# A change to a kernel

A Trainium2 kernel in raw Bass. Each change is traced through the code before it is run; then its result is given, and at the end why.

## The inputs

From the reference program:

~~~python
D_MODEL = 1024
BATCH = 1
SEQ = 512
DEPTH = 2
D_MLSTM = D_MODEL
N_MLSTM_HEADS = 4
MLSTM_HEAD_DIM = D_MLSTM // N_MLSTM_HEADS
D_CONV = D_MODEL
N_CONV_GROUPS = 8
D_MIX = D_MLSTM + D_CONV
D_IN_PROJ = 2 * D_MLSTM + 2 * D_CONV
MLSTM_CONV_K = 4
CONFORMER_CONV_K = 31
CHUNK = 128
D_FF = 4 * D_MODEL
N_ADA = 6
EPS = 1e-6
DEPTH_2 = 1
HEAD_DIM = 64
A_HEADS = 8
A_KV_HEADS = 2
IDX_HEADS = 8
IDX_DIM = 64
TOPK_MAX = 256
B_HEADS = 8
B_KV_HEADS = 2
WINDOW = 128
Q_BLOCK = 128
D_FF_2 = 4 * D_MODEL
ROPE_THETA = 10000.0
RMS_EPS = 1e-6
LN_EPS = 1e-6
A_Q = A_HEADS * HEAD_DIM
A_KV = A_KV_HEADS * HEAD_DIM
IDX_Q = IDX_HEADS * IDX_DIM
B_Q = B_HEADS * HEAD_DIM
B_KV = B_KV_HEADS * HEAD_DIM
SPLIT_SIZES = (A_Q, A_KV, A_KV, IDX_Q, IDX_DIM, IDX_HEADS, B_Q, B_KV, B_KV, D_MODEL, D_MODEL)
D_IN = sum(SPLIT_SIZES)
_drawn_inputs = setup_inputs
def setup_inputs(seed=0):
    out = dict(first_inputs(seed))
    for name, value in second_inputs(seed + 1).items():
        if name != "x":
            out[name + "_2"] = value
    return out
def setup_inputs(seed=0):
    import zlib
    import numpy as np
    out = dict(_drawn_inputs(seed))
    spreads = {}
    factors = {'b_conv_m': 4.332,
     'g_mh': 3.299,
     'b_dw': 3.629,
     'b_cn': 6.398,
     'attn_norm_w_2': 5.682,
     'idx_k_norm_w_2': 8.0,
     'idx_k_norm_b_2': 8.0,
     'sinks_2': 33.28,
     'mlp_norm_w_2': 3.331,
     'final_norm_w_2': 8.011}
    for name, (base, spread) in spreads.items():
        noise = np.random.default_rng([zlib.crc32(name.encode()), seed]).standard_normal(out[name].shape)
        drawn = base * np.exp(spread * noise) if base else spread * noise
        out[name] = __import__('jax').numpy.asarray(drawn.astype(out[name].dtype))
    for name, factor in factors.items():
        out[name] = (out[name] * factor).astype(out[name].dtype)
    return out
~~~

## The kernel

This version passes the check below. Parts that the changes do not touch are left out, as marked.

~~~python
from contextlib import ExitStack
import numpy as np
import concourse.bass as bass
from concourse import mybir
ALU = mybir.AluOpType
ACT = mybir.ActivationFunctionType
F32 = mybir.dt.float32
F32R = mybir.dt.float32r
P = 128
T = 512
D = 1024
NT = D // P
LAYERS = 2
HEADS = 4
BLK = T // P
# ... lines 16 to 35 left out
ADA_FIRST, ADA_GLU, ADA_UNITS, ADA_GROUP = 4, 8, 12, 3
# ... lines 37 to 40 left out
    def __init__(self, sem, layer=0, group=0):
        self.sem, self.layer, self.group = sem, layer, group
class Place:
    def __init__(self, layer=0, group=None):
        self.layer, self.group = layer, group
    def value(self, signal, n):
        v = n
        if signal.layer:
            v = self.layer * signal.layer + v
        if signal.group and self.group is not None:
            v = self.group * signal.group + v
        return v
class Steps:
    def __init__(self, eng, sem):
        self.eng, self.sem, self.n, self.loops, self.began = eng, sem, 0, [], []
# ... lines 56 to 59 left out
    def wait(self, n=None):
        v = self.n if n is None else n
        for register, per in self.loops:
            v = register * per + v
        self.eng.wait_ge(self.sem, v)
# ... lines 65 to 169 left out
def program(nc, w, out):
    ctx = ExitStack()
    with ctx:
# ... lines 173 to 180 left out
        SA, SB_, SC, SD = 0, SLOT, 2 * SLOT, 3 * SLOT
        SE = SD + NT * AROW
        SF = SE + NT * XROW
        SG, SH = SF + SLOT, SF + 2 * SLOT
# ... lines 185 to 208 left out
        mod = [sb(f"mod{l}", [P, 48]) for l in range(LAYERS)]
# ... lines 210 to 225 left out
        PM = [ps(f"side{i}") for i in range(4)]
        rb = PM[2][:]
        x_rows = region_f[:, SA:SA + BLK * D].rearrange("p (s d) -> p s d", s=BLK)
        c_rows = va[0:NT, 0, 0:P]
# ... lines 230 to 238 left out
        FIRST_RAW = [SG, SC, SD, SE]
        vtok = region_f[:, SF:SF + BLK * D].rearrange("p (s c) -> p s c", s=BLK)
# ... lines 241 to 267 left out
        out_rows = region_f[:, SC:SC + BLK * D].rearrange("p (s d) -> p s d", s=BLK)
# ... lines 269 to 287 left out
        x_loaded = Signal(sem("x_loaded"))
        c_loaded = Signal(sem("c_loaded"))
        first_loaded = [Signal(sem(f"first_ada_loaded{k}")) for k in range(ADA_FIRST)]
# ... lines 291 to 298 left out
        ada_cols = Signal(sem("ada_columns"), 0, ADA_GROUP)
# ... lines 300 to 303 left out
        r_ready = Signal(sem("rstd_ready"), 4)
        x_ready = Signal(sem("x_ready"), 16)
# ... lines 306 to 336 left out
        root_ready = Signal(sem("root_ready"), 4)
        r_small = Signal(sem("token_rstd_ready"), 4)
# ... lines 339 to 402 left out
        dve_sem = sem("vector_steps")
# ... lines 404 to 414 left out
        def square(m, t):
            return tile(SH if m == 1 else SF, t)
        def wait(eng, place, signal, n):
            eng.wait_ge(signal.sem, place.value(signal, n))
        def settled(eng):
            eng.sem_inc(passed, 1)
        def wait_loaded(eng, place, i):
            wait(eng, place, loaded[chunk_slot(i)], 16 * (i // RING + 1))
        def wait_used(eng, place, plan, i):
            counted = plan.used[i + 1] if i >= 0 else 2 * (i + 1)
            wait(eng, place, done, USED_FIRST + counted)
        def wait_done(eng, place, plan, o):
            wait(eng, place, done, USED_FIRST + plan.tile[o])
        def wait_taken(eng, place, o):
            wait(eng, place, taken[o % 4], o // 4 + 2)
        def wait_bank(eng, place, o):
            wait(eng, place, taken[o % 4], o // 4 + 1)
        def bank(o):
            return PB[o % 4]
        block = ctx.enter_context(nc.Block())
        @block.sync
        def _(sp):
            place = Place()
            def rows_of(ap):
                return ap.rearrange("(k p) c -> p k c", p=P)
            def load(plan, i, src, dst=None):
                wait_used(sp, place, plan, i - RING)
                settled(sp)
                slot = ring_f[:, chunk_slot(i), :, :]
                sp.dma_start(slot if dst is None else dst(slot), src).then_inc(loaded[chunk_slot(i)].sem, 16)
            def load_pair(plan, i, matrix, row, col, between=None):
                for kh in range(2):
                    load(plan, i + kh, rows_of(matrix(row + kh * KC * P, col)))
                    if kh == 0 and between is not None:
                        between()
            def load_ada(layer, columns, k, slot=SG):
                for b in range(2):
                    wait(sp, place, (ada_used, ada_summed)[b], k + 1)
                    settled(sp)
                    src = w["w_ada"][layer, b * 4 * P:(b + 1) * 4 * P, columns]
                    sp.dma_start(ada_raw(slot, b), rows_of(src)).then_inc(ada_loaded[b].sem, 16)
            def unit_cols(unit):
                return slice(unit * T, (unit + 1) * T)
            def load_group(plan, i0, first, second, g, k_ada=None):
                def group_ada(n):
                    if k_ada is not None:
                        load_ada(1, bass.ds(g * (ADA_GROUP * T) + n * T, T), k_ada + n)
                for p in range(4):
                    load_pair(plan, i0 + 2 * p, lambda r, c: first(r, c), 0, g * D + p * CW)
                    if p == 1:
                        group_ada(0)
                for p in range(4):
                    load_pair(plan, i0 + 8 + 2 * p, lambda r, c: second(r, c), g * D, p * CW,
# ... lines 468 to 480 stand in the diff
                           ("g_pre_mlp", V_GPREF), ("g_post_mlp", V_GPOSTF), ("b_conv_m", V_BCM),
                           ("g_mh", V_GMH), ("b_dw", V_BDW), ("g_cn", V_GCN), ("b_cn", V_BCN)]
                def param(dst, src):
                    sp.dma_start(dst, src).then_inc(params_loaded.sem, 16)
                def load_params():
                    for name, at in vectors:
                        src = w[name][l].rearrange("(t p) -> t p", p=P)
                        param(rows[at:at + src.shape[0], 0, :], src)
                    param(rows[0:32, 1, :], w["w_conv_m"][l].rearrange("k (t p) -> (k t) p", p=P))
                    for r, k0, k1, at in ((1, 0, 12, 32), (2, 12, 28, 0), (3, 28, CONV_C, 0)):
                        param(rows[at:at + (k1 - k0) * NT, r, :],
                              w["w_dw"][l, k0:k1].rearrange("k (t p) -> (k t) p", p=P))
                    param(bgate, w["b_gates"][l].rearrange("(g a) -> g a", a=1))
# ... lines 494 to 504 stand in the diff
                    if l == 0:
                        load_ada(l, unit_cols(ADA_FIRST + p), ADA_FIRST + p)
                for p in range(4):
                    load_pair(LAYER, I_XM + 2 * p, w_in, 0, p * CW)
                for i0, name in ((I_V, "w_v"), (I_Q, "w_q"), (I_K, "w_k")):
                    for c in range(2):
                        load(LAYER, i0 + c, w[name][l, 2 * c:2 * c + 2].rearrange("h (k p) e -> p (h k) e", p=P))
                for c, (r0, r1) in enumerate(((0, 2048), (2048, 3072))):
                    n = (r1 - r0) // T
                    load(LAYER, I_GATE + c,
                         w["w_gates"][l, r0:r1, :].rearrange("(a p h) g -> p a (h g)", p=P, h=HEADS),
                         lambda slot: gate_weights(slot, n))
                for p in range(4):
                    load_pair(LAYER, I_Z + 2 * p, w_in, 0, D + p * CW)
                def w_out(r, c):
                    return w["w_out"][l, r:r + KC * P, c:c + CW]
                for p in range(4):
                    load_pair(LAYER, I_OUT + 2 * p, w_out, D, p * CW)
                for p in range(4):
                    load_pair(LAYER, I_OUT + 8 + 2 * p, w_out, 0, p * CW)
                    if l == 0:
                        if p == 0:
                            wait(sp, place, head_done, 3 * HEADS)
                        load_ada(l, unit_cols(ADA_GLU + p), ADA_GLU + p, SB_)
                with sp.Fori(0, FF) as g:
                    place = Place(l, g)
                    load_group(LAYER, I_FF,
                               lambda r, c: w["w_ff1"][l, r:r + KC * P, bass.ds(c, CW)],
                               lambda r, c: w["w_ff2"][l, bass.ds(r, KC * P), c:c + CW],
                               g, ADA_UNITS if l == 0 else None)
                place = Place(l)
            place = Place(LAYERS)
            def w_in_2(n):
                def rows(r, c):
                    return w["w_in_2"][0, r:r + KC * P, c:c + n]
                return rows
            for p, (col, n) in enumerate(PROJ):
                if n == CW:
                    load_pair(SECOND, 2 * p, w_in_2(n), 0, col)
                else:
                    for kh in range(2):
                        load(SECOND, 2 * p + kh, rows_of(w_in_2(n)(kh * KC * P, col)), lambda slot: slot[:, :, 0:n])
                if p == 1:
                    for r, name in enumerate(("attn_norm_w_2", "mlp_norm_w_2", "final_norm_w_2")):
                        src = w[name][0] if r < 2 else w[name]
                        sp.dma_start(rows_2[r * NT:(r + 1) * NT, :],
                                     src.rearrange("(t p) -> t p", p=P)).then_inc(params_2.sem, 16)
                    sp.dma_start(idx_gain, w["idx_k_norm_w_2"][0].rearrange("(g a) -> g a", a=1)).then_inc(params_2.sem, 16)
                    sp.dma_start(idx_move, w["idx_k_norm_b_2"][0].rearrange("(g a) -> g a", a=1)).then_inc(params_2.sem, 16)
                    sp.dma_start(sink_row, w["sinks_2"]).then_inc(params_2.sem, 16)
                    for q in range(4):
                        sp.dma_start(C4[q * 32:(q + 1) * 32, :], w["rope_cos"][:, :]).then_inc(rope_loaded.sem, 16)
                        sp.dma_start(S4[q * 32:(q + 1) * 32, :], w["rope_sin"][:, :]).then_inc(rope_loaded.sem, 16)
# ... lines 558 to 562 left out
            with sp.Fori(0, FF) as g:
                place = Place(LAYERS, g)
# ... lines 565 to 567 left out
            for half in range(2):
                for e in range(2):
                    sp.wait_ge(out_ready[e].sem, 2 * (half + 1))
                sp.dma_start(out[0, :, half * T:(half + 1) * T].rearrange("(s p) d -> p s d", p=P),
                             out_rows[:, :, half * T:(half + 1) * T]).then_inc(stored, 16)
            sp.wait_ge(stored, 32)
        @block.gpsimd
        def _(pool):
# ... lines 576 to 601 left out
            def sum_squares(place, m, chain):
                for t in range(1, NT - 1):
                    wait(pool, place, sq_ready, 8 * m + t + 1)
                    if t > 1:
                        wait(pool, place, sq_sums, (NT - 2) * chain + t - 1)
# ... lines 607 to 620 left out
            for l in range(LAYERS):
                place = Place(l)
# ... lines 623 to 639 left out
                with pool.Fori(0, FF) as g:
                    for i in range(I_FF, I_FF + FF_CHUNKS):
                        low_part(Place(l, g), LAYER, i)
                sum_squares(place, 3, 1)
            place = Place(LAYERS)
# ... lines 645 to 654 left out
            with pool.Fori(0, FF) as g:
                for i in range(J_FF, J_FF + FF_CHUNKS):
                    low_part(Place(LAYERS, g), SECOND, i)
            sum_squares(place, 2, 1)
        @block.scalar
        def _(act):
# ... lines 661 to 668 left out
            class Ahead:
                def __init__(self, plan, made):
                    self.plan, self.made = plan, made
                def of(self, place, i, last=None):
                    upto = i + AHEAD + 1
                    if last is not None:
# ... lines 675 to 684 left out
            def norm_stats(place, m, src, ready):
# ... lines 686 to 690 left out
                deviation(place, PM[3][:, 0:BLK], D, root_ready)
            def split_high(place, n, move=None):
                for t in range(NT):
                    wait(act, place, hv_ready, 8 * n + t + 1)
                    if move is not None:
# ... lines 696 to 699 left out
            def mlp_group(place, plan, ahead, i0, o0, sums=None, last=None):
# ... lines 701 to 709 left out
                if sums is None:
# ... lines 711 to 743 left out
            for t in range(NT):
                wait(act, Place(), xt_done, t + 1)
                act.activation(X[:, t, :], PB[t % 4][:], ACT.Copy).then_inc(x_ready.sem, 1)
            for l in range(LAYERS):
                place = Place(l)
                ahead = Ahead(LAYER, AHEAD)
                norm_stats(place, 0, lambda t: X[:, t, :], lambda t: wait(act, place, x_ready, t + 1))
# ... lines 751 to 919 left out
                norm_stats(place, 2, lambda t: X[:, t, :], lambda t: wait(act, place, x_ready, 8 + t + 1))
                split_high(place, 1, lambda t: shift[:, NT + t:NT + t + 1])
                with act.Fori(0, FF - 1) as g:
                    steps.enter(g, 0)
                    mlp_group(Place(l, g), LAYER, Ahead(LAYER, I_FF + AHEAD), I_FF, O_FF)
                    steps.leave(FF - 1)
                mlp_group(Place(l, FF - 1), LAYER, Ahead(LAYER, I_FF + AHEAD), I_FF, O_FF, (3, lambda t: tile(SE, t)))
            place = Place(LAYERS)
            ahead = Ahead(SECOND, AHEAD)
            norm_stats(place, 0, lambda t: X[:, t, :], lambda t: wait(act, place, x_ready, t + 1))
# ... lines 930 to 1027 left out
            with act.Fori(0, FF - 1) as g:
                steps.enter(g, 0)
                mlp_group(Place(LAYERS, g), SECOND, Ahead(SECOND, J_FF + AHEAD), J_FF, U_FF)
                steps.leave(FF - 1)
            mlp_group(Place(LAYERS, FF - 1), SECOND, Ahead(SECOND, J_FF + AHEAD), J_FF, U_FF,
# ... lines 1033 to 1038 left out
        @block.vector
        def _(dve):
            steps = Steps(dve, dve_sem)
            pending = []
            def ada_take():
                while pending:
                    place, k, dst = pending.pop()
                    wait(dve, place, ada_cols, k + 1)
                    settled(dve)
                    steps.did(dve.tensor_copy(dst, PM[1][:, 0:4]))
            def ada_unit(place, k, dst, slot=SG):
                wait(dve, place, ada_summed, k + 1)
                for b in range(2):
                    if k < ADA_FIRST:
                        wait(dve, place, first_loaded[k], 32)
                    else:
                        wait(dve, place, ada_loaded[b], 16 * (k + 1 - ADA_FIRST))
                    for kk in range(4):
                        c_col = cact[:, 4 * b + kk:4 * b + kk + 1]
                        if b and kk == 3:
                            ada_take()
                        if b + kk:
                            if kk:
                                steps.wait()
                            else:
                                wait(dve, place, ada_used, k + 2)
                            ins = dve.scalar_tensor_tensor(ada_acc[:] if b and kk == 3 else PM[0][:], ada_raw(slot, b)[:, kk, :],
                                                           c_col, PM[0][:], ALU.mult, ALU.add)
                        else:
                            ins = dve.tensor_scalar(PM[0][:], ada_raw(slot, b)[:, kk, :], c_col, None, ALU.mult)
                        if kk < 3:
                            steps.did(ins)
                        elif b == 0:
                            ins.then_inc(ada_used.sem, 1)
                        else:
                            ins.then_inc(ada_summed.sem, 1)
                pending.append((place, k, dst))
            def refine(sums, n, count, signal):
                r, y = root[:, 0:count], inv_cols[:, 0:count]
                v, q = sums[:, 2 * P:2 * P + count], sums[:, 3 * P:3 * P + count]
                steps.did(dve.tensor_scalar(v, sums[:, 0:count], 1.0 / n, EPS, ALU.mult, ALU.add))
                steps.did(dve.reciprocal(y, r))
                steps.wait()
                steps.did(dve.tensor_tensor(q, v, y, ALU.mult))
                steps.wait()
                steps.did(dve.scalar_tensor_tensor(q, q, -0.5, y, ALU.mult, ALU.mult))
                steps.wait()
                dve.scalar_tensor_tensor(y, q, 1.5, y, ALU.add, ALU.mult).then_inc(signal.sem, 1)
            def token_rstd(place, m):
                wait(dve, place, root_ready, m + 1)
                settled(dve)
                refine(PM[3], D, BLK, r_small)
                wait(dve, place, r_ready, m + 1)
# ... lines 1092 to 1097 stand in the diff
                def low(t):
                    wait(dve, place, hh_ready, 8 * n + t + 1)
                    dve.scalar_tensor_tensor(tile_r(SB_, t), va[:, t % 2, :], move(t), tile_r(SA, t).bitcast(F32),
                                             ALU.add, ALU.subtract).then_inc(hs_ready.sem, 1)
                value(0)
                for t in range(NT):
                    if t + 1 < NT:
                        if t:
                            wait(dve, place, hs_ready, 8 * n + t)
                        value(t + 1)
                    low(t)
            def residual(place, m, x0, slot, gain):
                token_rstd(place, m)
                for t in range(0, NT, 2):
                    for u in (t, t + 1):
                        if u >= 4:
                            wait(dve, place, x_ready, x0 + u - 3)
                        steps.did(dve.tensor_tensor(PB[u % 4][:], tile(slot, u), rb, ALU.mult))
                    for u in (t, t + 1):
                        steps.wait(steps.n - 1 + u - t)
                        dve.scalar_tensor_tensor(X[:, u, :], PB[u % 4][:], gain(u), X[:, u, :],
                                                 ALU.mult, ALU.add).then_inc(x_ready.sem, 1)
            def mlp_group(place, plan, o0, k0, between=None, dst=lambda t: tile(SE, t)):
                def low(t):
                    wait(dve, place, fh_ready, k0 + t + 1)
                    dve.tensor_tensor(tile_r(SD, t), va[:, t % 2, :], tile_r(SC, t).bitcast(F32),
                                      ALU.subtract).then_inc(fs_ready.sem, 1)
                for t in range(NT):
                    wait(dve, place, relu_ready, k0 + t + 1)
                    if t >= 2:
                        wait(dve, place, fs_ready, k0 + t - 1)
                    dve.scalar_tensor_tensor(va[:, t % 2, :], bank(o0 + t)[:], 0.0, sqt[:, t % 2, :],
                                             ALU.max, ALU.mult).then_inc(taken[(o0 + t) % 4].sem, 1)
                    if t:
                        low(t - 1)
                low(NT - 1)
                for t in range(NT):
                    if between is not None and t % 2 == 0:
                        between(t // 2)
                    o = o0 + NT + t
                    wait_done(dve, place, plan, o)
                    dve.tensor_tensor(dst(t), bank(o)[:], dst(t), ALU.add).then_inc(taken[o % 4].sem, 1)
            def clear_y(place):
                steps.did(dve.memset(region_f[:, SE:SE + SLOT], 0.0))
            def conv_pair(place, t0, taps, weight, src, dst, bias, signal, begin=0, end=None):
                end = taps if end is None else end
                steps.wait()
                for k in range(begin, end):
                    for t in (t0, t0 + 1):
                        wk = cols[:, weight + k * NT + t:weight + k * NT + t + 1]
                        running = PM[2 + t % 2][:]
                        sum_in = tile(dst, t) if k == begin else running
                        sum_out = tile(dst, t) if k == end - 1 else running
                        if k == 0:
                            ins = dve.tensor_scalar(sum_out, src(t, k, T), wk, bias(t), ALU.mult, ALU.add)
                        else:
                            if k > begin:
                                steps.wait(steps.n - 1 if k < taps - 1 or t == t0 else steps.n)
                            ins = dve.scalar_tensor_tensor(sum_out, src(t, k, T), wk, sum_in, ALU.mult, ALU.add)
                        if k < taps - 1:
                            steps.did(ins)
                        else:
                            ins.then_inc(signal.sem, 1)
                if end == taps:
                    wait(dve, place, signal, t0 + 2)
            def long_conv(place, t0, begin=0, end=CONV_C):
                conv_pair(place, t0, CONV_C, V_WDW, gated, SC, lambda t: cols[:, V_BDW + t:V_BDW + t + 1], cv_ready,
                          begin, end)
            def short_conv(place, t0):
                for t in (t0, t0 + 1):
                    wait_taken(dve, place, O_XM + t)
                conv_pair(place, t0, CONV_M, V_WCM, xm, SF, lambda t: zero, c4_ready)
            dve.wait_ge(consts.sem, 1)
            steps.did(dve.tensor_scalar(neg_ident, ident[0:HEADS, 0:HEADS], -1.0, None, ALU.mult))
            dve.wait_ge(c_act.sem, 1)
            def take_params(place):
                wait(dve, place, cols_done, 1)
                src = params_bank(place.layer)
# ... lines 1176 to 1191 stand in the diff
                                                   ALU.add, ALU.mult))
                steps.did(dve.tensor_copy(shift[:, 0:NT], md[:, 0:NT]))
                steps.wait()
                normalise(place, 0, 0, lambda t: scale[:, t:t + 1], lambda t: shift[:, t:t + 1])
                steps.did(dve.memset(region_f[:, SD:SE].rearrange("p (t c) -> p t c", t=NT)[:, :, 0:CONV_C - 1], 0.0))
                steps.did(dve.memset(region_f[:, SE:SF].rearrange("p (t c) -> p t c", t=NT)[:, :, 0:CONV_M - 1], 0.0))
                def modulation(k, slot=SG):
                    if l == 0:
                        ada_unit(place, k, md[:, 4 * k:4 * k + 4], slot)
                def glu(p):
                    for t in (2 * p, 2 * p + 1):
                        o = o_glua(t)
                        wait_taken(dve, place, o_glub(t))
                        wait_done(dve, place, LAYER, o)
                        dve.tensor_tensor(gated(t, CONV_C - 1, T), bank(o)[:], tile(SC, t),
                                          ALU.mult).then_inc(taken[o % 4].sem, 1)
                    for t in (2 * p, 2 * p + 1):
                        wait_taken(dve, place, o_glua(t))
                def xm_low(*tiles):
                    for t in tiles:
                        wait(dve, place, xmh_ready, t + 1)
                        dve.tensor_tensor(tile_r(SH, t), xm(t, CONV_M - 1, T), tile_r(SG, t).bitcast(F32),
                                          ALU.subtract).then_inc(xms_ready.sem, 1)
                def xc_low(*tiles):
                    for t in tiles:
                        wait(dve, place, xch_ready, t + 1)
                        dve.tensor_tensor(tile_r(SF, t), tile(SF, t), tile_r(SG, t).bitcast(F32),
                                          ALU.subtract).then_inc(xcs_ready.sem, 1)
                late = 14 if l == 0 else 24
                modulation(4)
                glu(0)
                modulation(5)
                long_conv(place, 0, 0, 14)
                glu(1)
                modulation(6)
                long_conv(place, 0, 14, 29)
                glu(2)
                modulation(7)
                long_conv(place, 0, 29)
                long_conv(place, 2, 0, 14)
                glu(3)
                ada_take()
                if l:
                    long_conv(place, 2, 14, 20)
                short_conv(place, 0)
                if l:
                    long_conv(place, 2, 20, 24)
                short_conv(place, 2)
                xm_low(0, 1, 2, 3)
                short_conv(place, 4)
                xm_low(4, 5)
                short_conv(place, 6)
                xm_low(6, 7)
# ... lines 1245 to 1323 left out
                settled(dve)
                refine(PM[2], P, BLK * NT, crn_small)
# ... lines 1326 to 1358 left out
                settled(dve)
                wait(dve, place, crn_ready, NT)
                refine(PM[3], 2 * P, BLK * HEADS, hrn_small)
# ... lines 1362 to 1397 left out
                with dve.Fori(0, FF) as g:
                    per_group = DVE_GROUP if l == 0 else 0
                    steps.enter(g, per_group)
                    inner = Place(l, g)
                    def between(n):
                        if n < ADA_GROUP:
                            ada_unit(inner, ADA_UNITS + n, mod[1][:, bass.ds(g * (4 * ADA_GROUP) + 4 * n, 4)])
                        else:
                            ada_take()
                    mlp_group(inner, LAYER, O_FF, 0, between if l == 0 else None)
                    steps.leave(FF)
                residual(place, 3, 16, SE, lambda t: scale[:, 3 * NT + t:3 * NT + t + 1])
            place = Place(LAYERS)
# ... lines 1411 to 1414 left out
            def normalise_2(m, n, gain):
                token_rstd(place, m)
# ... lines 1417 to 1588 left out
            with dve.Fori(0, FF - 1) as g:
                steps.enter(g, 0)
                mlp_group(Place(LAYERS, g), SECOND, U_FF, 0, dst=lambda t: X[:, t, :])
                steps.leave(FF - 1)
            mlp_group(Place(LAYERS, FF - 1), SECOND, U_FF, 0, dst=lambda t: X[:, t, :])
            def rows_out(t):
                o = U_LAST + t
                dve.wait_ge(rows_done.sem, t + 1)
                dve.tensor_copy(out_rows[:, :, t * P:(t + 1) * P],
                                bank(o)[:].rearrange("p (s c) -> p s c", s=BLK)).then_inc(out_ready[1].sem, 1)
            token_rstd(place, 2)
            for t in range(NT):
                dve.scalar_tensor_tensor(tile(SE, t), X[:, t, :], cols[:, 2 * NT + t:2 * NT + t + 1], rb,
                                         ALU.mult, ALU.mult).then_inc(final_ready.sem, 1)
                if t % 2 and t >= 3:
                    rows_out(t - 2)
            rows_out(NT - 1)
        @block.tensor
        def _(pe):
            def product(out_ap, high, low, rhs_high, rhs_low, start, stop):
                pe.matmul(out_ap, high, rhs_high, start=start, stop=False)
                pe.matmul(out_ap, low, rhs_high, start=False, stop=False)
                return pe.matmul(out_ap, high, rhs_low, start=False, stop=stop)
            def use_chunk(place, plan, i, jobs, need=None, width=P):
                wait(pe, place, low_ready, plan.split(i))
                s = chunk_slot(i)
                for o, parts, start, stop in jobs:
                    if start:
                        wait_bank(pe, place, o)
                    for n, (kk, c, (hs, ls), k) in enumerate(parts):
                        if need is not None:
                            need(k)
                        ins = product(bank(o)[0:width, :], ring_high[:, s, kk, c:c + width], ring_low[:, s, kk, c:c + width],
                                      tile_r(hs, k), tile_r(ls, k), start and n == 0, stop and n == len(parts) - 1)
                    ins.then_inc(done.sem, 1)
            def use_pair(place, plan, i, o, slots, need=None):
                for kh in range(2):
                    use_chunk(place, plan, i + kh,
                              [(o + m, [(kk, m * P, slots, KC * kh + kk) for kk in range(KC)], kh == 0, kh == 1)
                               for m in range(2)], need)
            def use_half(place, plan, i, o, slots, kh, need):
                use_chunk(place, plan, i + kh,
                          [(o + m, [(kk, m * P, slots, KC * kh + kk) for kk in range(KC)], kh == 0, kh == 1)
                           for m in range(2)], need)
            class Need:
                def __init__(self, waiting):
                    self.waiting, self.seen = waiting, set()
                def __call__(self, k):
                    if k not in self.seen:
                        self.seen.add(k)
                        self.waiting(k)
            def token_sums(sums, squares, start, stop):
                for s in range(BLK):
                    ins = pe.matmul(sums[:, s:s + 1], squares[:, s * P:(s + 1) * P], ones[:, 0:1],
                                    start=start and s == 0, stop=stop and s == BLK - 1)
                return ins
            def spread(dst, columns):
                for s in range(BLK):
# ... lines 1647 to 1653 stand in the diff
                for t in range(NT) if chain is None else (NT - 1,):
# ... lines 1655 to 1660 stand in the diff
                wait(pe, place, ada_summed, k + 2)
                for c in range(4):
                    ins = pe.matmul(PM[1][:, c:c + 1], ada_acc[:, c * P:(c + 1) * P], ones[:, 0:1], start=True, stop=True)
                ins.then_inc(ada_cols.sem, 1)
            def mlp_group(place, plan, i0, o0, k0, between=None):
                h = Need(lambda k: wait(pe, place, hs_ready, 8 + k + 1))
                for p in range(4):
                    use_pair(place, plan, i0 + 2 * p, o0 + 2 * p, (SA, SB_), h)
                f = Need(lambda k: wait(pe, place, fs_ready, k0 + k + 1))
                for p in range(4):
                    use_pair(place, plan, i0 + 8 + 2 * p, o0 + NT + 2 * p, (SC, SD), f)
                    if between is not None:
                        between(p)
            pe.wait_ge(consts.sem, 1)
            pe.wait_ge(c_loaded.sem, 16)
            pe.transpose(PM[0][:, 0:NT], c_rows, ident[0:NT, 0:NT]).then_inc(c_cols.sem, 1)
            for t in range(NT):
                if t == 0:
                    pe.wait_ge(x_loaded.sem, 16 * BLK)
                if t >= 4:
                    pe.wait_ge(x_ready.sem, t - 3)
                for s in range(BLK):
                    ins = pe.transpose(PB[t % 4][:, s * P:(s + 1) * P], x_rows[:, s, t * P:(t + 1) * P], ident[:])
# ... lines 1684 to 1700 stand in the diff
                    use_pair(place, LAYER, I_GLU + 4 * p + 2, o_glua(2 * p), (SA, SB_), h)
                    if l == 0:
                        ada_columns(place, ADA_FIRST + p)
                for p in range(4):
                    use_pair(place, LAYER, I_XM + 2 * p, O_XM + 2 * p, (SA, SB_), h)
                for i0, o0, ready, slots in ((I_V, O_V, xms_ready, (SG, SH)), (I_Q, O_Q, xcs_ready, (SG, SF)),
                                             (I_K, O_K, xcs_ready, (SG, SF))):
                    x = Need(lambda k: wait(pe, place, ready, k + 1))
                    for c in range(2):
                        use_chunk(place, LAYER, i0 + c,
                                  [(o0 + 2 * hd + e, [(2 * (hd - 2 * c) + kt, e * P, slots, 2 * hd + kt)
                                                      for kt in range(2)], True, True)
                                   for hd in (2 * c, 2 * c + 1) for e in range(2)], x)
                def value_transposes(j):
                    if j == 0:
                        for t in range(4, NT):
                            wait_taken(pe, place, O_V + t)
                    wait_bank(pe, place, O_VT + j)
                    for q in range(4):
                        ins = pe.transpose(bank(O_VT + j)[:, q * P:(q + 1) * P],
                                           xm(4 * (j % 2) + q, CONV_M - 1 + j // 2 * P, P), ident[:])
                    ins.then_inc(vtr_done.sem, 1)
                n = 0
                for i, kinds in ((I_GATE, (0, 1)), (I_GATE + 1, (2,))):
                    wait_loaded(pe, place, i)
                    weights = gate_weights(ring_f[:, chunk_slot(i), :, :], 2 * len(kinds))
                    for a, kind in enumerate(kinds):
                        o0 = (O_Q, O_K, O_V)[kind]
                        for dt in range(2):
                            for hd in range(HEADS):
                                t = 2 * hd + dt
                                wait_taken(pe, place, o0 + t)
                                src = (tile(SH, t), tile(SG, t), xm(t, CONV_M - 1, T))[kind]
                                ins = pe.matmul(PM[0][0:8, :], weights[:, 2 * a + dt, 8 * hd:8 * hd + 8], src,
                                                start=n == 0, stop=n == 3 * NT - 1)
                                n += 1
                                if a == len(kinds) - 1 and dt == 1 and hd == HEADS - 1:
                                    ins.then_inc(done.sem, 1)
                                if n % 3 == 0:
                                    value_transposes(n // 3 - 1)
                wait_used(pe, place, LAYER, I_GATE + 1)
                pe.sem_inc(gates_done.sem, 1)
                z = Need(lambda k: None)
                def gate_product(c):
                    use_half(place, LAYER, I_Z + c // 2 * 2, O_Z + c // 2 * 2, (SA, SB_), c % 2, z)
                def conv_mean(t):
                    if t < SHARED:
                        wait(pe, place, cv_ready, t + 1)
                    else:
                        wait(pe, place, tap_used, TAPS - SHARES + t - SHARED + 1)
                    if t < 2:
                        wait(pe, place, acol_ready, 1)
                    else:
# ... lines 1754 to 1766 left out
                settled(pe)
# ... lines 1768 to 1901 left out
                for p in range(4):
                    use_half(place, LAYER, I_OUT + 8 + 2 * p, O_OUTH + 2 * p, (SF, SG), 0, y)
                    if l == 0 and p:
                        ada_columns(place, ADA_GLU + p - 1)
                    use_half(place, LAYER, I_OUT + 8 + 2 * p, O_OUTH + 2 * p, (SF, SG), 1, y)
                if l == 0:
                    ada_columns(place, ADA_GLU + 3)
                norm_sums(place, 1, 0)
                norm_sums(place, 2)
                with pe.Fori(0, FF) as g:
                    inner = Place(l, g)
                    def between(p):
                        if p < ADA_GROUP:
                            ada_columns(inner, ADA_UNITS + p)
                    mlp_group(inner, LAYER, I_FF, O_FF, 0, between if l == 0 else None)
                norm_sums(place, 3, 1)
            place = Place(LAYERS)
# ... lines 1919 to 1921 left out
            norm_sums(place, 0)
# ... lines 1923 to 1964 left out
            def unit(u):
                wd, h = u // 8, u % 8
                return wd, h, wd % 4, h // 4, wd >= 4
            def qk(u):
                wd, h, qb, kv, a = unit(u)
# ... lines 1970 to 1989 left out
            def pv(u):
                wd, h, qb, kv, a = unit(u)
# ... lines 1992 to 2031 left out
            norm_sums(place, 1, 0)
            with pe.Fori(0, FF - 1) as g:
                mlp_group(Place(LAYERS, g), SECOND, J_FF, U_FF, 0)
            mlp_group(Place(LAYERS, FF - 1), SECOND, J_FF, U_FF, 0)
            norm_sums(place, 2, 1)
# ... lines 2037 to 2050 left out
def kernel(**inputs):
# ... lines 2052 to 2060 left out
    out = nc.dram_tensor("out_x", (1, T, D), F32, kind="ExternalOutput").ap()
# ... lines 2062 to 2064 left out
~~~

## The check

Each version is built for the chip and then run in the instruction-level simulator with its race detector on. The run must end, and the outputs must be finite and agree with the reference within bounds. A version can fail by a data race, a semaphore race, a deadlock, NaN or inf, wrong values, a read of memory that it has not written, or a refusal by the build. The simulator fills memory that was never written with NaN and refuses most reads of bytes that still belong to an earlier tile.

## Change 1, to the kernel above

~~~diff
--- before.py
+++ after.py
@@ -468,13 +468,15 @@
                               (lambda: group_ada(2)) if p == 3 else None)
                     if p == 1:
                         group_ada(1)
-            sp.dma_start(c_rows, w["c"][0].rearrange("(t p) -> t p", p=P)).then_inc(c_loaded.sem, 16)
-            for s in range(BLK):
-                sp.dma_start(x_rows[:, s, :], w["x"][0, s * P:(s + 1) * P, :]).then_inc(x_loaded.sem, 16)
             def load_first(unit):
                 for b in range(2):
                     src = w["w_ada"][0, b * 4 * P:(b + 1) * 4 * P, unit_cols(unit)]
                     sp.dma_start(ada_raw(FIRST_RAW[unit], b), rows_of(src)).then_inc(first_loaded[unit].sem, 16)
+            sp.dma_start(c_rows, w["c"][0].rearrange("(t p) -> t p", p=P)).then_inc(c_loaded.sem, 16)
+            load_first(0)
+            for s in range(BLK):
+                sp.dma_start(x_rows[:, s, :], w["x"][0, s * P:(s + 1) * P, :]).then_inc(x_loaded.sem, 16)
+            load_first(1)
             for l in range(LAYERS):
                 place = Place(l)
                 vectors = [("b_ada", V_BADA), ("g_pre_mix", V_GPREM), ("g_post_mix", V_GPOSTM),
@@ -494,11 +496,10 @@
                 def w_in(r, c):
                     return w["w_in"][l, r:r + KC * P, c:c + CW]
                 if l == 0:
-                    load_first(0)
                     wait(sp, place, consts, 1)
                     load_params()
-                    for unit in range(1, ADA_FIRST):
-                        load_first(unit)
+                    load_first(2)
+                    load_first(3)
                 for p in range(4):
                     load_pair(LAYER, I_GLU + 4 * p, w_in, 0, 3 * D + p * CW)
                     load_pair(LAYER, I_GLU + 4 * p + 2, w_in, 0, 2 * D + p * CW, load_params if l and p == 0 else None)
@@ -1092,6 +1093,8 @@
             def normalise(place, m, n, gain, move):
                 if place.layer or m:
                     token_rstd(place, m)
+                else:
+                    wait(dve, place, r_ready, 1)
                 def value(t):
                     dve.scalar_tensor_tensor(va[:, t % 2, :], X[:, t, :], gain(t), rb,
                                              ALU.mult, ALU.mult).then_inc(hv_ready.sem, 1)
@@ -1176,16 +1179,21 @@
                 steps.did(dve.tensor_copy(cols[:, 0:V_BCN + NT], src[:, 0:V_BCN + NT]))
                 steps.did(dve.tensor_copy(cols[:, V_WCM:V_WDW + CONV_C * NT], src[:, V_WCM:V_WDW + CONV_C * NT]))
                 steps.wait()
-            for k in range(1):
+            for k in range(ADA_FIRST):
                 ada_unit(Place(), k, mod[0][:, 4 * k:4 * k + 4], FIRST_RAW[k])
-            token_rstd(Place(), 0)
-            for k in range(1, ADA_FIRST):
-                ada_unit(Place(), k, mod[0][:, 4 * k:4 * k + 4], FIRST_RAW[k])
+                if k == 2:
+                    take_params(Place())
+            wait(dve, Place(), root_ready, 1)
+            settled(dve)
+            refine(PM[3], D, BLK, r_small)
             ada_take()
             for l in range(LAYERS):
                 place = Place(l)
                 md = mod[l]
-                take_params(place)
+                if l:
+                    take_params(place)
+                else:
+                    steps.wait()
                 steps.did(dve.tensor_tensor(md[:, 0:16], md[:, 0:16], cols[:, V_BADA:V_BADA + 16], ALU.add))
                 steps.wait()
                 steps.did(dve.scalar_tensor_tensor(scale[:, 0:NT], md[:, 8:16], 1.0, cols[:, V_GPREM:V_GPREM + NT],
@@ -1647,7 +1655,7 @@
                     ins = pe.matmul(dst[:, s * P:(s + 1) * P], columns[:, s:s + 1].to_broadcast([P, P]), ident[:],
                                     start=True, stop=True)
                 return ins
-            def norm_sums(place, m, chain=None):
+            def norm_sums(place, m, chain=None, between=None):
                 if chain is not None:
                     wait(pe, place, sq_sums, (NT - 2) * (chain + 1))
                     token_sums(PM[3], square(m, 0), True, False)
@@ -1655,6 +1663,8 @@
                     wait(pe, place, sq_ready, 8 * m + t + 1)
                     ins = token_sums(PM[3], square(m, t), t == 0, t == NT - 1)
                 ins.then_inc(sq_summed.sem, 1)
+                if between is not None:
+                    between()
                 wait(pe, place, r_small, m + 1)
                 spread(PM[2], inv_cols[:, 0:BLK]).then_inc(r_ready.sem, 1)
             def ada_columns(place, k):
@@ -1684,17 +1694,20 @@
                 ins.then_inc(xt_done.sem, 1)
             for l in range(LAYERS):
                 place = Place(l)
+                if l == 0:
+                    ada_columns(place, 0)
+                    ada_columns(place, 1)
+                    wait(pe, place, x_ready, 5)
                 wait(pe, place, params_loaded, 16 * PARAM_DMAS)
-                if l == 0:
-                    wait(pe, place, x_ready, 5)
                 settled(pe)
                 for r, n in ((0, V_BCN + NT), (1, P), (2, P), (3, (CONV_C - 28) * NT)):
                     ins = pe.transpose(params_bank(l)[:, r * P:r * P + n], rows[0:n, r, :], ident[0:n, 0:n])
                 ins.then_inc(cols_done.sem, 1)
-                norm_sums(place, 0)
                 if l == 0:
-                    for k in range(ADA_FIRST):
-                        ada_columns(place, k)
+                    norm_sums(place, 0, between=lambda: ada_columns(place, 2))
+                    ada_columns(place, 3)
+                else:
+                    norm_sums(place, 0)
                 h = Need(lambda k: wait(pe, place, hs_ready, k + 1))
                 for p in range(4):
                     use_pair(place, LAYER, I_GLU + 4 * p, o_glub(2 * p), (SA, SB_), h)
~~~

### Trace

1. The hunks, in order.
 - Sync, first part: `load_first` is defined earlier. The issue order becomes c, unit 0 (SG), four x loads (SA), unit 1 (SC).
 - Sync, layer 0: `load_first(0)` is removed here. After the wait on `consts` come `load_params()`, then units 2 (SD) and 3 (SE).
 - `normalise`: an `else` adds `wait(dve, place, r_ready, 1)` for layer 0, m = 0.
 - Vector preamble: four ada units run in one loop with `take_params(Place())` after k = 2. Then come a wait on `root_ready`, `refine`, and `ada_take()`. In layer 0 `steps.wait()` replaces `take_params`.
 - `norm_sums`: gains a `between` call after `sq_summed` and before the wait on `r_small`.
 - Tensor, layer 0: `ada_columns(0)` and `(1)` precede the parameter transposes, `(2)` sits inside `norm_sums(0)`, and `(3)` follows it. PM[1], PM[2], PM[3] and `params_bank` are touched.

2. Sync names and memory. `load_first` calls `unit_cols`, `rows_of`, `ada_raw` and `FIRST_RAW`; the first two are defined above in the same function, and the others outside it. Each unit holds two halves of 4 x 512 floats, 4096 floats in all. x_rows is `region_f[:, SA:SA + BLK * D]`, also 4096 floats. SG, SC, SD and SE are distinct from SA, so x and unit 1 do not overlap.

3. Does any count mix? Each unit has its own semaphore, `first_loaded[unit]`, and two DMAs of 16 give the 32 that `wait(dve, place, first_loaded[k], 32)` asks for. `x_loaded` still gets 4 x 16 = 64 against `16 * BLK`. `c_loaded` gets 16. The Trainium skill's page on DMA says only the full increment means all the data has landed; every one of these waits asks for the full count, so reordered issue is harmless.

4. Unit 1 now goes into SC before `wait(sp, place, consts, 1)`. Could the constant setup write SC? The gpsimd setup is left out. Among the printed accesses, nothing else touches SC before the GLU section, which comes after the units. Unit 0 into SG was already ahead of that wait, and the parameter loads stay behind it. No fault shows in print.

5. Vector, units 0 and 1. Unit k starts at `wait(dve, place, ada_summed, k + 1)`, so the semaphore begins at 1 and reaches k + 2 when unit k ends. Unit 0 ends with `ada_summed` = 2. PE, after the eight x transposes, meets `ada_columns(place, 0)`, which waits for 2, writes PM[1] and raises `ada_cols` to 1. Unit 1, at b = 1 and kk = 3, takes unit 0 with `ada_cols` >= 1, then writes `ada_acc`. The wait on `ada_cols` orders that write after PE's reads of `ada_acc`. `ada_summed` becomes 3, and `ada_columns(1)` proceeds to `ada_cols` = 2.

6. Is PM[1] overwritten by `ada_columns(1)` while the copy of unit 0 still reads it? The copy is `steps.did(...)`, and the same kk = 3 branch runs `steps.wait()` before the instruction that increments `ada_summed`. The copy is therefore complete before `ada_summed` reaches 3. The same line covers every later k.

7. Unit 2 waits for `first_loaded[2]`. Sync issues it after the `consts` wait and the parameter DMAs, none of which waits on DVE or PE. At kk = 3 unit 2 takes unit 1 with `ada_cols` >= 2, already supplied, and `ada_summed` becomes 4.

8. `take_params` then waits for `cols_done` = 1. PE reaches those transposes after `ada_columns(1)`, which needed only unit 1. It waits for `x_ready` 5, from ACT copying X, and for `params_loaded`, from sync. Neither needs DVE to go beyond this point, so there is no cycle. Both waits still precede `settled(pe)` and the transposes.

9. Which bank is `params_bank(0)`, now read at a different time? Its definition is left out. In the passing order the transposes were followed by token sums in PM[3], `spread` in PM[2], `ada_columns` in PM[1] and unit products in PM[0], all before `take_params` read it. A source in any of those would have been damaged, so it is none of them. The wait for `x_ready` 5, the copy of tile 4 out of PB[0], fits PB[0]. Now it is read earlier, while PE is only in PM[3] and PM[1]. GLU products need `hs_ready`, which DVE raises after `take_params`. No bank conflict follows.

10. Unit 3 at kk = 3 takes unit 2 and needs `ada_cols` = 3. Does PE sit in `norm_sums` waiting for `r_small`, which DVE gives only later? PE sums the squares, increments `sq_summed`, and then runs `between()`, that is `ada_columns(2)`, needing `ada_summed` 4, which unit 2 gave. Only after that comes `wait(pe, place, r_small, m + 1)`. The cycle is avoided by that placement. The squares come from ACT, which needs only X and writes SF, clear of all raw slots.

11. After unit 3 (`ada_summed` = 5), DVE waits for `root_ready` 1. ACT raises it after `sq_summed`, which needs nothing from DVE beyond units 0 and 1. `refine(PM[3], D, BLK, r_small)` then reads sums that PE and ACT have finished with, and raises `r_small` to 1. PE spreads into PM[2], raises `r_ready` to 1, and runs `ada_columns(3)`, whose 5 is met, so `ada_cols` = 4. The `ada_take()` after `refine` needs 4. PE waits on DVE's `refine`, and DVE issues it before the take, so the order holds.

12. Does anything read PM[2] before `r_ready`? The old `token_rstd` waited; the new preamble does not. `rb` is first read in `value`, inside `normalise`. With `place.layer` 0 and m 0 the new `else` waits `r_ready` >= 0 * 4 + 1. The branches with `token_rstd` are unchanged for layer 1. X is covered as well: `root_ready` follows the sums of squares, which ACT formed after writing every X tile.

13. Layer 0 modulation reads `md[:, 0:16]` and `cols`. Unit 3's columns are written by the copy in the final `ada_take`, counted by `steps.did`. The `else: steps.wait()` waits for that count. `cols` was completed by the `steps.wait()` at the end of `take_params`. The next unit on SG, unit 4, waits for `ada_used` and `ada_summed` of 5, both reached by unit 3.

14. No new operand shape arises: every moved instruction keeps its form. The `dve_sem` counts follow trace order, and no loop is open there.

15. Weighing. Every wait finds its increment, and nothing printed is unordered. The riskiest points are the `ada_cols` = 3 wait inside unit 3, closed by `between()` ahead of the `r_small` wait, and the `rb` read, closed by the `r_ready` wait in `normalise`. The remaining doubt is the unprinted constant setup against SC. The forecast is a pass.

Verdict before the run: it passes the check (chance of passing: 90 in 100).

### Result

The version passed the check.

## Why change 1 passed

A near version failed with a data race:

~~~text
RaceCondition: Single-core race (core 0)
READ(mod0) without proper synchronization with prior op WRITE(mod0) which is DVE instruction #44, but this READ is only synchronized with DVE instructions through #43.
Prior Instruction I-4935 : DVE TensorCopy out=[dt.float32@mod0_set+12:[[48, 128], [1, 4]]] in=[dt.float32@side1_set:[[512, 128], [1, 4]]]  update:S[vector_steps]++1
Current Instruction I-4936 : DVE TensorTensor out=[dt.float32@mod0_set:[[48, 128], [1, 16]]] in=[dt.float32@mod0_set:[[48, 128], [1, 16]], dt.float32@cols_set:[[512, 128], [1, 16]]] op=AluOpType.add  update:S[vector_steps]++1
~~~

From that version to this one:

~~~diff
--- before.py
+++ after.py
@@ -1193,4 +1193,6 @@
                 if l:
                     take_params(place)
+                else:
+                    steps.wait()
                 steps.did(dve.tensor_tensor(md[:, 0:16], md[:, 0:16], cols[:, V_BADA:V_BADA + 16], ALU.add))
                 steps.wait()
~~~

The easiest place to break is the removal of layer 0's `take_params(place)` from the line before the first use of `md`. In the earlier kernel the last `ada_take()` copied `PM[1][:, 0:4]` into `mod[0]`, and `take_params` followed it. That function ends in `steps.wait()`, which also covered the copy.

The change moves `take_params(Place())` to after unit 2, before the copy for unit 3 exists. That copy, issued by `ada_take()` after `refine`, writes `md` columns 12 to 15, and the next vector instruction reads `md[:, 0:16]`. `else: steps.wait()` restores the order: `steps.n` already counts the copy.

The near version differs only by lacking those two lines. Its message names exactly this pair: a `TensorCopy` into `mod0_set+12`, four wide, and a `TensorTensor` reading sixteen columns of `mod0_set`, synchronized only through instruction #43 when the write is #44. The deciding rule is in the message, and the Trainium skill's Vector engine page agrees: program order and the DRAIN after every Vector op do not by themselves make a same-engine read after write safe.

PE also stays live, because `between()` runs `ada_columns(place, 2)` before the wait on `r_small`, so unit 3 can get `ada_cols` 3.

The trace in hindsight. The forecast was right. Step 13 decided the race the near version shows: it names unit 3's copy and the `else: steps.wait()` that covers it, though step 15 ranked other places as riskier. Step 10 closed the possible cycle through `r_small`.

Step 9 rested on the left-out definition of `params_bank`; elimination ruled out only the four PM banks, and PB[0] was inferred from the wait for `x_ready` 5. Steps 10 and 11 leaned on the left-out body of `norm_stats`, and step 4 on the left-out constant setup. The pass shows no fault in the simulator from the early load into SC or the earlier parameter read; a chip was not run.

To carry over. When a call that ends in a semaphore wait is moved earlier on the Vector queue, list the writes issued after its new place and check that each still meets a wait before its first reader, even on the same engine.
